# A change to a kernel

A Trainium2 kernel in Tile. Each change is traced through the code before it is run; then its result is given, and at the end why.

## The inputs

From the reference program:

~~~python
D_MODEL = 1024
BATCH = 1
SEQ = 512
DEPTH = 1
D_MIX = 2 * D_MODEL
D_ML = D_MIX // 2
N_ML_HEADS = 4
ML_HEAD_DIM = D_ML // N_ML_HEADS
QK_CONV = 4
ML_CHUNK = 128
D_CV = D_MIX - D_ML
CV_KERNEL = 31
N_IN = 2 * D_ML + D_ML + D_ML + 2 * N_ML_HEADS + 2 * D_CV
D_FF = ((8 * D_MODEL // 3 + 127) // 128) * 128
FFN_KERNEL = 3
N_MOD = 6
EPS = 1e-6
DEPTH_2 = 2
CHUNK = 64
Q_BLOCK = 128
N_MIXERS = 2
FOX_HEADS = 16
FOX_HEAD_DIM = D_MODEL // FOX_HEADS
HGRN_EXPAND = 128
HGRN_HEADS = D_MODEL // HGRN_EXPAND
HGRN_HEAD_DIM = HGRN_EXPAND
D_FF_2 = -(-8 * D_MODEL // (3 * 256)) * 256
N_FOX = (DEPTH_2 + 1) // 2
N_HGRN = DEPTH_2 // 2
_drawn_inputs = setup_inputs
def setup_inputs(seed=0):
    out = dict(first_inputs(seed))
    for name, value in second_inputs(seed + 1).items():
        if name != "x":
            out[name + "_2"] = value
    return out
def setup_inputs(seed=0):
    import zlib
    import numpy as np
    out = dict(_drawn_inputs(seed))
    spreads = {}
    factors = {'qk_conv_b': 8.0,
     'igate_b': 200.0,
     'cv_ln_b': 4.023,
     'ffn_conv_b': 3.252,
     'hgrn_gnorm_2': 133.042}
    for name, (base, spread) in spreads.items():
        noise = np.random.default_rng([zlib.crc32(name.encode()), seed]).standard_normal(out[name].shape)
        drawn = base * np.exp(spread * noise) if base else spread * noise
        out[name] = __import__('jax').numpy.asarray(drawn.astype(out[name].dtype))
    for name, factor in factors.items():
        out[name] = (out[name] * factor).astype(out[name].dtype)
    return out
~~~

## The kernel

This version passes the check below. Parts that the changes do not touch are left out, as marked.

~~~python
from contextlib import contextmanager
import numpy as np
import concourse.bass as bass
import concourse.tile as tile
from concourse import mybir
from concourse.masks import make_identity
F32 = mybir.dt.float32
F32R = mybir.dt.float32r
U8 = mybir.dt.uint8
AF = mybir.ActivationFunctionType
ALU = mybir.AluOpType
PSUM = bass.MemoryType.PSUM
T = 512
HALVES = (slice(0, 256), slice(256, 512))
D = 1024
KB = 8
NH = 4
CVK = 31
FFB = 22
CHUNKS = [(0, 8), (8, 7), (15, 7)]
FOXH = 16
EPS = 1e-6
_PCOLS = [
# ... lines 24 to 28 left out
PCOL = {}
# ... lines 30 to 33 left out
NP_ = _o
def cols(v):
    v = np.asarray(v)
    v = v.reshape(-1, v.shape[-1] // 128, 128)
    return np.ascontiguousarray(v.transpose(2, 0, 1)).reshape(128, -1)
def units(w, starts):
    kb = w.shape[0] // 128
    u = np.stack([w[:, s:s + 128].reshape(kb, 128, 128).transpose(1, 0, 2) for s in starts])
    return np.ascontiguousarray(u).reshape(len(starts), 128, kb * 128)
def units_tok(w, start):
    u = []
    for g in range(4):
        blk = w[:, start + g * 256:start + (g + 1) * 256].reshape(2, 4, 128, 256)
        u.append(blk.transpose(0, 2, 1, 3).reshape(2, 128, 1024))
    return np.ascontiguousarray(np.concatenate(u))
def seq(start, n):
    return [start + 128 * i for i in range(n)]
def layout(inp):
# ... lines 52 to 54 left out
    P = np.zeros((128, NP_), np.float32)
    def put(name, a):
        o, w = PCOL[name]
        P[:a.shape[0], o:o + w] = a
# ... lines 59 to 84 left out
    def ffn(tag, up, down, first, second):
        out["up" + tag] = units(up, [s for j in range(FFB) for s in (first + 128 * j, second + 128 * j)])
        for i, (c0, n) in enumerate(CHUNKS):
            out["dn%s%d" % (tag, i)] = units(down[c0 * 128:(c0 + n) * 128], seq(0, 8))
# ... lines 89 to 102 left out
class Weights:
    def __init__(self, k, names):
        self.k = k
        self.src = [(n, u) for n, order in names for u in order]
        self.raw = []
        self.done = self.taken = 0
        self.ready = []
    def load(self, upto):
        k = self.k
        while len(self.raw) < min(upto, len(self.src)):
            n, u = self.src[len(self.raw)]
            ap = k.A[n]
            t = k.wp.tile([128, 1024], F32, name="w", tag="w", bufs=k.bufs["w"])[:, 0:ap.shape[2]]
            k.nc.sync.dma_start(t, ap[u])
            self.raw.append(t)
    def split(self, upto):
        k, nc = self.k, self.k.nc
        while self.done < min(upto, len(self.src)):
            self.load(self.done + 1)
            raw = self.raw[self.done]
            size = raw.shape[1]
            wh = k.wp.tile([128, 1024], F32R, name="wh", tag="wh", bufs=k.bufs["wh"])[:, 0:size]
            nc.scalar.copy(wh, raw)
            wl = k.wp.tile([128, 1024], F32R, name="wl", tag="wl", bufs=k.bufs["wl"])[:, 0:size]
            k.V.tensor_sub(wl, raw, wh.bitcast(F32))
            self.ready.append((wh, wl))
            self.done += 1
    def take_blocks(self, tag):
        k = self.k
        self.load(self.done + 1)
        raw = self.raw[self.done]
        parts = []
        for i in range(2):
            src = raw[:, i * 512:(i + 1) * 512]
            parts.append(k.hilo(src, tag))
        self.done += 1
        self.taken += 1
        return Blocks([p[0] for p in parts]), Blocks([p[1] for p in parts])
    def take(self, n=128, ahead=2, load=True):
        self.split(self.taken + 1 + ahead)
        if load:
            self.load(self.taken + 1 + self.k.load_ahead)
        self.taken += 1
        v = lambda t: t.rearrange("p (k n) -> p k n", n=n)
        wh, wl = self.ready.pop(0)
        return v(wh), v(wl)
class Blocks:
    def __init__(self, tiles):
        self.tiles = tiles
    def __getitem__(self, at):
        return self.tiles[at[1] // 4][:, at[1] % 4 * 128:at[1] % 4 * 128 + 128]
class Out:
    def __init__(self, k):
        self.k, self.y, self.last = k, [None] * KB, {}
        self.ss = k.blk("ss")
    def square(self, m, hf):
        k = self.k
        c = slice(0, T) if hf is None else HALVES[hf]
        if m == KB - 1:
            self.last[hf] = k.tmp(shape=[128, 256])
            k.nc.scalar.activation(self.last[hf], self.y[m][:, c], AF.Square)
        else:
            k.square_acc(self.ss[:, c], self.y[m][:, c], m == 0)
    def r(self, hf):
        return self.k.rms(self.ss[:, HALVES[hf]], D, [self.last[hf]])
class Norm:
    def __init__(self, k, g, gn, name=None):
        self.k, self.g, self.gn, self.name = k, g, gn, name
        self.U, self.rb, self.n, self.done = [], {}, [0, 0], set()
        self.ss, self.last, self.box = None, {}, {"r": {}}
    def chain(self, out, hf):
        k = self.k
        yield
        r = out.r(hf)
        yield
        self.out = out
        self.rb[hf] = k.bcast(r)
        while self.n[hf] < KB:
            yield
            self.upto(self.n[hf] + 1, hf)
    def upto(self, n, hf):
        while self.n[hf] < min(n, KB):
            self.block(self.n[hf], hf)
            self.n[hf] += 1
            if self.n[hf] == KB:
                self.k.sides.append(self.pre(hf))
# ... lines 189 to 194 left out
        hi, lo = self.U[j][0][:, c], self.U[j][1][:, c]
        nc.scalar.activation(hi, x, AF.Copy, scale=s)
        k.V.scalar_tensor_tensor(lo, x, s, hi.bitcast(F32), op0=ALU.mult, op1=ALU.subtract)
# ... lines 198 to 204 left out
    def pre(self, hf):
        k, c = self.k, HALVES[hf]
        yield
        r = self.box["r"][hf] = k.rms(self.ss[:, c], D, [self.last[hf]])
        yield
        if "rb" not in self.box:
            self.box["rb"] = k.blk("rb")
        k.nc.scalar.copy(self.box["rb"][:, c], k.bcast(r))
        self.done.add(hf)
    def get(self, kb, hf):
        k = self.k
        while hf not in self.rb:
            k.slot()
        self.upto(kb + 2, hf)
        return self.U[kb]
    def finish(self):
        while len(self.done) < 2:
            self.k.slot()
        if self.name:
            self.k.dump(self.name, self.k.X)
class ModNorm:
    box = None
    def __init__(self, k, g, gain, shift):
        self.k, self.g, self.gain, self.shift = k, g, gain, shift
        self.U, self.rb, self.n, self.ss = [], {}, [0, 0], None
# ... lines 230 to 234 left out
        rb = k.bcast(r)
# ... lines 236 to 250 left out
        rb = k.tmp(shape=[128, 256])
        k.nc.scalar.copy(rb, k.bcast(r))
        self.rb[hf] = rb
# ... lines 254 to 269 left out
    def finish(self):
        self.k.dump("x1", self.k.X)
class Final:
    def __init__(self, k, g):
        self.k, self.g = k, g
    def chain(self, out, hf):
        k, c = self.k, HALVES[hf]
        yield
        r = out.r(hf)
        yield
        rb = k.bcast(r)
        o = k.out.rearrange("p (k t) -> p k t", k=KB)
        for j in range(KB):
            x = k.X[j][:, c]
            k.residual(x, out.y[j][:, c], rb, self.g[:, j:j + 1])
            k.nc.sync.dma_start(o[:, j, c], x)
class Kernel:
    def __init__(self, tc, A, out, dump=None, stop=None):
        self.tc, self.nc, self.A, self.out = tc, tc.nc, A, out
        self.dump_fn, self.stop = dump, stop
        self.V, self.PE = self.nc.vector, self.nc.tensor
        self.load_ahead = 5
        self.posts, self.sides = [], []
        self.waiting = []
        self.maxside, self.rate, self.credit = 2, 1.0, 0.0
    def dump(self, name, tiles):
        if self.dump_fn:
            self.dump_fn(self, name, tiles)
    def blk(self, tag, dt=F32, shape=None):
        return self.bp.tile(shape or [128, T], dt, name=tag, tag=tag, bufs=self.bufs[tag])
    def tmp(self, dt=F32, shape=None):
        return self.blk("t", dt, shape)
    def mm(self, shape=None):
        return self.pp.tile(shape or [128, T], F32, name="mm", tag="mm", bufs=4)
    def ax(self, shape=None):
        return self.pp.tile(shape or [128, T], F32, name="ax", tag="ax", bufs=4)
    def small(self, shape, dt=F32, tag="sm", bufs=6):
        return self.sp.tile(shape, dt, name=tag, tag=tag, bufs=bufs)
    def const(self, shape, name, dt=F32):
        return self.cp.tile(shape, dt, name=name, tag=name)
    def p(self, name, i=0, n=1):
        o, _ = PCOL[name]
        return self.par[:, o + i:o + i + n]
    def post(self, fn, lag=1):
        self.posts.append([lag, fn])
# ... lines 315 to 329 left out
    def fill(self, gen, late=1000000):
        p = self.tc.cur_priority
        self.tc.cur_priority = p + late
        for _ in gen:
            pass
        self.tc.cur_priority = p
    def side(self, gen):
        self.waiting.append(gen)
    def flush_posts(self):
        while self.posts:
            self.posts.pop(0)[1]()
    def drain(self):
        while self.sides or self.waiting:
            self.credit = 0.0
            self.slot()
        self.flush_posts()
    def mm3(self, ps, lhs, rhs, start, stop):
        (lh, ll), (rh, rl) = lhs, rhs
        mm = self.PE.matmul
        mm(ps, lh, rh, start=start, stop=False)
        mm(ps, lh, rl, start=False, stop=False)
        mm(ps, ll, rh, start=False, stop=stop)
    def unit(self, U, evac, lag=1):
        wh, wl = self.W.take()
        ps = self.mm()
        kb = wh.shape[1]
        for k in range(kb):
            self.mm3(ps, (wh[:, k], wl[:, k]), U[k], k == 0, k == kb - 1)
            if k in (2, 5) or k == kb - 1:
                if k == kb - 1:
                    self.post(lambda: evac(ps), lag)
                self.slot()
    def unit_tok(self, U, evac, lag=1):
        ws = [self.W.take(256), self.W.take(256)]
        mm = self.PE.matmul
        for tb in range(4):
# ... lines 366 to 377 left out
    def group(self, n, get, evacs, kb=KB, ahead=1):
        ws = [self.W.take(ahead=n - 1 + ahead if i == 0 else 0, load=i == 0) for i in range(n)]
        pss = [self.mm() for _ in range(n)]
        for k in range(kb):
            U = get(k)
            for (wh, wl), ps in zip(ws, pss):
                self.mm3(ps, (wh[:, k], wl[:, k]), U, k == 0, k == kb - 1)
            if k == kb - 1:
                for ps, ev in zip(pss, evacs):
                    self.post(lambda ps=ps, ev=ev: ev(ps), 0)
            self.slot()
    def group_halves(self, norm, evacs, extra=None):
# ... lines 390 to 392 left out
        for hf, c in enumerate(HALVES):
# ... lines 394 to 398 left out
            for e, (k, i) in enumerate(sorted(((k, i) for k in range(KB) for i in range(n)), key=key)):
                U = norm.get(k, hf)
# ... lines 401 to 408 left out
        for ps, ev in zip(pss, evacs):
# ... lines 410 to 424 left out
    def col_sums(self, ps, ss, more=()):
        src, n = [ss, *more], ps.shape[1]
        for i, a in enumerate(src):
            for tb in range(n):
                self.PE.matmul(ps[:, tb], a[:, tb * 128:(tb + 1) * 128], self.ones[:, 0:ps.shape[2]],
                               start=i == 0 and tb == 0, stop=i == len(src) - 1 and tb == n - 1)
    def rpow(self, v):
        r = self.small([128, v.shape[1]], tag="r")
        self.nc.gpsimd.tensor_tensor(r, v, self.neghalf[:, 0:v.shape[1]], op=ALU.pow)
        return r
    def bcast(self, r):
        n = r.shape[1]
        ps = self.ax([128, n * 128])
        for tb in range(n):
            self.PE.transpose(ps[:, tb * 128:(tb + 1) * 128], r[:, tb:tb + 1].to_broadcast([128, 128]), self.ident)
        return ps
    def rms(self, ss, n, more=()):
        tbs = ss.shape[1] // 128
        ps = self.ax([128, tbs, 128])
        self.col_sums(ps, ss, more)
        v = self.small([128, tbs], tag="v")
        self.V.tensor_scalar(v, ps[:, :, 0], 1.0 / n, EPS, op0=ALU.mult, op1=ALU.add)
        return self.rpow(v)
    def square_acc(self, ss, src, first):
        nc = self.nc
        if first:
            nc.scalar.activation(ss, src, AF.Square)
        else:
            sq = self.tmp(shape=list(src.shape))
            nc.scalar.activation(sq, src, AF.Square)
            self.V.tensor_add(ss, ss, sq)
    def hilo(self, src, tag, tag2=None):
        nc = self.nc
        hi, lo = self.blk(tag, F32R), self.blk(tag2 or tag, F32R)
        nc.scalar.copy(hi, src)
        self.V.tensor_sub(lo, src, hi.bitcast(F32))
        return hi, lo
    def setup(self):
        nc = self.nc
        self.par = self.const([128, NP_], "par")
        nc.sync.dma_start(self.par, self.A["par"])
        self.ident = self.const([128, 128], "ident")
        make_identity(nc, self.ident)
        self.identr = self.const([128, 128], "identr", F32R)
        self.V.tensor_copy(self.identr, self.ident)
        self.ones = self.const([128, 128], "ones")
        self.V.memset(self.ones, 1.0)
        self.neghalf = self.const([128, 16], "neghalf")
        self.V.memset(self.neghalf, -0.5)
    def load_x(self):
        X = []
        src = self.A["xT"].rearrange("p (k t) -> p k t", k=KB)
        for k in range(KB):
            t = self.blk("X")
            self.nc.sync.dma_start(t, src[:, k])
            X.append(t)
        return X
    def rows_hilo(self, src, tag):
        n = src.shape[0]
        hi, lo = self.blk(tag, F32R, [n, T]), self.blk(tag, F32R, [n, T])
        self.nc.scalar.copy(hi, src)
        self.V.tensor_sub(lo, src, hi.bitcast(F32))
        return hi, lo
    def row_bcast(self, rows, h):
        hi, lo = rows
        n = hi.shape[0]
        ps = self.ax()
        sel = self.identr[0:n, h:h + 1].to_broadcast([n, 128])
        self.PE.matmul(ps, sel, hi, start=True, stop=False)
        self.PE.matmul(ps, sel, lo, start=False, stop=True)
        return ps
    def ada_load(self, j):
        raw = [self.blk("H") for _ in range(4)]
        for i in range(4):
            self.nc.sync.dma_start(raw[i], self.A["ada0"][j][:, i * 512:(i + 1) * 512])
        return raw
    def ada_cols(self, ps, raw):
        for i in range(2):
            for k in range(KB):
                o = k % 2 * 256 + i * 128
                self.PE.matmul(ps[:, i], raw[k // 2][:, o:o + 128], self.cs[:, k:k + 1].to_broadcast([128, 128]),
                               start=k == 0, stop=k == KB - 1)
    def ada_acc(self, acc, raw, ks):
        for k in ks:
            a, src = acc[:, k % 2], raw[k // 2][:, k % 2 * 256:(k % 2 + 1) * 256]
            if k < 2:
                self.V.tensor_scalar(a, src, self.cs[:, k:k + 1], None, op0=ALU.mult)
            else:
                self.V.scalar_tensor_tensor(a, src, self.cs[:, k:k + 1], a, op0=ALU.mult, op1=ALU.add)
# ... lines 514 to 520 left out
        def work():
            for k in range(KB):
                src = raws[k]
                if k == 0:
                    self.V.tensor_scalar(acc, src, self.cs[:, 0:1], None, op0=ALU.mult)
                else:
                    self.V.scalar_tensor_tensor(acc, src, self.cs[:, k:k + 1], acc, op0=ALU.mult, op1=ALU.add)
                yield
        def fin():
            ps = self.ax([128, 4, 128])
            self.col_sums(ps, acc)
            self.V.tensor_add(m[:, i * 4:(i + 1) * 4], ps[:, :, 0], self.p("ada_b", 16 + i * 4, 4))
        self.fill(work(), 500000)
        return fin
    def start(self):
# ... lines 536 to 538 left out
        X = self.load_x()
# ... lines 540 to 548 left out
        self.V.scalar_tensor_tensor(self.cs, th, 1.0, half_c, op0=ALU.add, op1=ALU.mult)
# ... lines 550 to 558 left out
        def acc(j, part):
            if j < KB and j not in by_pe:
                if j not in accs:
                    accs[j] = self.tmp(shape=[128, 2, 256])
                self.ada_acc(accs[j], raws[j], range(part * 4, part * 4 + 4))
# ... lines 564 to 585 left out
        def low(j):
            t, hi = ms.pop(j)
            lo = self.blk("U", F32R)
            self.V.tensor_sub(lo, t, hi.bitcast(F32))
            U.append((hi, lo))
        def norm(j):
            if j < KB:
                self.V.tensor_mul(X[j], X[j], rb)
# ... lines 594 to 600 left out
        rb = self.tmp()
# ... lines 602 to 630 left out
            def run(part):
                for i, k in part:
                    wh, wl = ws[i]
                    self.mm3(pss[i], (wh[:, k], wl[:, k]), U[k], k == 0, k == KB - 1)
# ... lines 635 to 644 left out
    def first(self):
# ... lines 646 to 648 left out
        G, Y = [], []
        cvw = self.p("cv_dw_w", 0, 248)
        th_ = {}
        def ev_gt(j):
            def f(ps):
                th_[j] = self.tmp()
                nc.scalar.activation(th_[j], ps, AF.Tanh, scale=0.5)
            return f
# ... lines 657 to 674 left out
        def ev_a(j):
            def f(ps):
                g = self.blk("G")
                self.V.scalar_tensor_tensor(g, th_.pop(j), 1.0, ps, op0=ALU.add, op1=ALU.mult)
                G.append(g)
                self.fill(conv(j))
            return f
        for ps, ev in zip(pss, [ev_gt(0), ev_a(0), ev_gt(1), ev_a(1), ev_gt(2), ev_a(2)]):
# ... lines 683 to 690 left out
        V = [[self.blk("X") for _ in range(2)] for _ in range(4)]
        H = [None] * 8
        qk, tho = {}, {}
        def ev_qk(h, i):
            def f(ps):
                blk = (i // 2) * 8 + h * 2 + i % 2
                w = lambda j: self.p("qk_conv_w", j * 16 + blk)
                t = self.tmp()
                nc.scalar.activation(t, ps, AF.Identity, scale=w(3), bias=self.p("qk_conv_b", blk))
                for s in range(1, 4):
                    self.V.scalar_tensor_tensor(t[:, s:], ps[:, :T - s], w(3 - s), t[:, s:], op0=ALU.mult, op1=ALU.add)
                q = self.blk("Q")
                nc.scalar.activation(q, t, AF.Silu)
                qk[h, i] = q
            return f
        def ev_o(i):
            def f(ps):
                tho[i] = self.blk("Q")
                nc.scalar.activation(tho[i], ps, AF.Tanh, scale=0.5)
            return f
        def ev_v(h):
            def f(tb, ps):
                nc.scalar.copy(V[tb][h // 2][:, (h % 2) * 256:(h % 2) * 256 + 256], ps)
            return f
# ... lines 715 to 724 left out
        X = self.X = self.load_x()
        def ev_h(n):
            def f(ps):
                mix.y[n] = self.blk("Q")
                nc.scalar.copy(mix.y[n], ps)
            return f
        def getH(k):
            while H[k] is None:
                self.slot()
            return H[k]
# ... lines 735 to 748 left out
        def ev_y(n, ps, hf):
            c = slice(0, T) if hf is None else HALVES[hf]
            self.V.tensor_add(mix.y[n][:, c], mix.y[n][:, c], ps[:, c])
            mix.square(n, hf)
        def getY(k):
            while len(yhl) <= k:
                self.slot()
            return yhl[k]
        fins.pop(0)()
        fins.append(self.ada_part(mod, 4, "U", "U"))
        self.group(4, getY, [lambda ps, n=n: ev_y(n, ps, None) for n in range(4)])
        fins.pop(0)()
        fins.append(self.ada_part(mod, 5, "U", "U"))
        def modulation():
            yield
            yield
            for f in fins:
                f()
            fins.clear()
            yield
            self.V.tensor_mul(gm, g1, self.p("mix_post_g", 0, 8))
            self.V.scalar_tensor_tensor(gp2, sc2, 1.0, self.p("ffn_pre_g", 0, 8), op0=ALU.add, op1=ALU.mult)
        self.sides.append(modulation())
        self.tail(yhl, mix, ev_y, nxt)
        def ada_g2(j):
            if j in (2, 4):
                fins.append(self.ada_part(mod, 5 + j // 2, "G", "Q"))
            if j in (10, 12):
                fins.pop(0)()
            if j == 16:
                self.fox_setup()
                self.lower_bound()
                self.level_masks()
            if j == 12:
                self.V.tensor_mul(self.gm2, g2, self.p("ffn_post_g", 0, 8))
        return nxt, ada_g2
    def gate_chain(self, ps):
        nc = self.nc
        g8 = self.blk("Q", shape=[8, T])
        self.V.tensor_scalar(g8, ps, self.p("gate_b")[0:8], None, op0=ALU.add)
        F = self.blk("Q", shape=[8, T])
        yield
        yield from self.cum_logsig(F, g8, 8)
        yield
        selI = self.ident[0:8, 0:4]
        selF = self.const([8, 4], "selF")
        self.V.tensor_scalar(selF, self.ident[0:8, 4:8], -1.0, None, op0=ALU.mult)
        yield
        psA = self.ax([4, T])
        self.PE.matmul(psA, selI, g8, start=True, stop=False)
        self.PE.matmul(psA, selF, F, start=False, stop=True)
        psF = self.ax([4, T])
        self.PE.matmul(psF, self.ident[0:8, 4:8], F, start=True, stop=True)
        yield
        Ar = self.blk("Q", shape=[4, T])
        self.V.tensor_copy(Ar, psA)
        M = self.blk("Q", shape=[4, T])
        self.V.tensor_tensor_scan(M, Ar, Ar, 0.0, op0=ALU.max, op1=ALU.max)
# ... lines 807 to 809 left out
        self.V.tensor_scalar(negM, M, -1.0, None, op0=ALU.mult)
        self.negM = self.rows_hilo(negM, "rb")
        yield
        yield
        pc = self.ax([128, 2, 4, 4])
        for tb in range(4):
            ts = slice(tb * 128, (tb + 1) * 128)
            self.PE.matmul(pc[:, 0, tb], Ar[:, ts], self.ident[0:4, 0:4], start=True, stop=True)
            self.PE.matmul(pc[:, 1, tb], mt[:, ts], self.ident[0:4, 0:4], start=True, stop=True)
        yield
        self.acol = self.const([128, 4, 4], "acol")
        self.V.tensor_copy(self.acol, pc[:, 0])
        self.em2 = self.const([128, 4, 4], "em2")
        nc.scalar.activation(self.em2, pc[:, 1], AF.Exp, scale=-2.0)
        self.dump("gates", [Ar, mt])
    def ml_head(self, h, qk, V, tho, H):
# ... lines 826 to 829 left out
        self.dump("qk%d" % h, q + k)
        nb = self.row_bcast(self.negM, h)
        yield
        E = []
        for sb in range(4):
            n = T - sb * 128
            e = self.tmp()
            nc.scalar.activation(e[:, :n], nb[:, sb * 128:], AF.Exp, bias=self.acol[:, sb, h:h + 1])
            nc.gpsimd.affine_select(out=e[:, 0:128], in_=e[:, 0:128], pattern=[[1, 128]],
                                    compare_op=ALU.is_ge, fill=0.0, base=0, channel_multiplier=-1)
            E.append(e)
        def scores(sb):
            n = T - sb * 128
            s = self.ax()
            for d in range(2):
                self.PE.matmul(s[:, :n], k[d][:, sb * 128:(sb + 1) * 128], q[d][:, sb * 128:],
                               start=d == 0, stop=d == 1)
            return s
        def mul(sb, s):
            n = T - sb * 128
            self.V.scalar_tensor_tensor(E[sb][:, :n], s[:, :n], 1.0 / 16, E[sb][:, :n], op0=ALU.mult, op1=ALU.mult)
# ... lines 851 to 890 left out
        self.V.tensor_scalar(d2, d2, EPS, None, op0=ALU.mult)
        v = self.small([128, 4], tag="v")
        self.V.scalar_tensor_tensor(v, pc[:, 0:4, 0], 1.0 / 256, d2, op0=ALU.mult, op1=ALU.add)
        r = self.rpow(v)
        yield
        rb = self.bcast(r)
        yield
        rbs = self.tmp()
        nc.scalar.copy(rbs, rb)
        hn = []
        for e in range(2):
# ... lines 902 to 906 left out
        for e in range(2):
            hb = h * 2 + e
            t = hn[e]
            self.V.scalar_tensor_tensor(t, tho[hb], 1.0, t, op0=ALU.add, op1=ALU.mult)
            self.dump("h%d" % hb, [t])
            H[hb] = self.hilo(t, "H")
    def y_chain(self, Y, ys, out):
        nc = self.nc
        for _ in range(2):
            yield
        mu = self.ax()
        self.PE.matmul(mu, self.ones, ys, start=True, stop=True)
        vs = self.blk("ss")
        for j in range(8):
            yield
            self.V.scalar_tensor_tensor(Y[j], mu, -1.0 / D, Y[j], op0=ALU.mult, op1=ALU.add)
            if j < 7:
                self.square_acc(vs, Y[j], j == 0)
# ... lines 925 to 930 left out
        rb = self.blk("rb")
        nc.scalar.copy(rb, self.bcast(r))
        for j in range(8):
            yield
            t = self.tmp()
            self.V.scalar_tensor_tensor(t, Y[j], self.p("cv_ln_g", j), rb, op0=ALU.mult, op1=ALU.mult)
            nc.scalar.activation(t, t, AF.Silu, bias=self.p("cv_ln_b", j))
            self.dump("y%d" % j, [t])
            out.append(self.hilo(t, "G", "Y"))
    def cum_logsig(self, out, x, n):
        nc = self.nc
        a = self.tmp(shape=[n, T])
        self.V.scalar_tensor_tensor(a, x, -1.0, x, op0=ALU.mult, op1=ALU.max)
        yield
        nc.scalar.activation(a, a, AF.Exp, scale=-1.0)
        nc.scalar.activation(a, a, AF.Ln, bias=1.0)
        yield
        b = self.tmp(shape=[n, T])
        self.V.scalar_tensor_tensor(b, x, 0.0, a, op0=ALU.min, op1=ALU.subtract)
        for tb in range(4):
            ts = slice(tb * 128, (tb + 1) * 128)
            self.V.tensor_tensor_scan(out[:, ts], self.ones[0:n, :], b[:, ts],
                                      0.0 if tb == 0 else out[:, tb * 128 - 1:tb * 128],
                                      op0=ALU.mult, op1=ALU.add)
    def residual(self, x, y, rb, g):
        t = self.tmp(shape=list(x.shape))
        self.V.tensor_mul(t, y, rb)
        self.V.scalar_tensor_tensor(x, t, g, x, op0=ALU.mult, op1=ALU.add)
    def ffn(self, norm, nxt, beside=lambda j: None):
        nc = self.nc
        box = norm.box
        out = Out(self)
        acc = out.y
        s_ = {}
        def ev_g(j):
            def f(ps):
                s_[j] = s = self.tmp()
                if box is None:
                    t = self.ffn_conv(ps, FFB + j)
                else:
                    t = self.tmp()
                    self.V.tensor_mul(t, ps, box["rb"])
                nc.scalar.activation(s, t, AF.Silu)
                if box is not None:
                    self.V.tensor_mul(s, s, box["rb"])
            return f
        def ev_u(j, F):
            def f(ps):
                s = s_.pop(j)
                t = self.ffn_conv(ps, j) if box is None else ps
                self.V.tensor_mul(s, s, t)
                F.append(self.hilo(s, "H"))
            return f
        def ev_d(ci, m, ps, hf=None):
            c = slice(0, T) if hf is None else HALVES[hf]
            if ci == 0:
                acc[m] = self.blk("Y")
                nc.scalar.copy(acc[m], ps)
            else:
                self.V.tensor_add(acc[m][:, c], acc[m][:, c], ps[:, c])
            if ci == len(CHUNKS) - 1:
                out.square(m, hf)
        for ci, (c0, n) in enumerate(CHUNKS):
            F = []
# ... lines 995 to 1002 left out
            def getF(k):
                while len(F) <= k:
                    self.slot()
                return F[k]
            ev = lambda m: lambda ps, ci=ci: ev_d(ci, m, ps)
            self.group(2, getF, [ev(0), ev(1)], kb=n)
            last = ci == len(CHUNKS) - 1
            for m in range(2, 4 if last else 8):
                self.unit(F, ev(m))
            if last:
                self.tail(F, out, lambda m, ps, hf: ev_d(ci, m, ps, hf), nxt)
    def ffn_conv(self, ps, b):
        nc = self.nc
        t = self.tmp()
        w = lambda i: self.p("ffn_conv_w", i * 44 + b)
        nc.scalar.activation(t, ps, AF.Identity, scale=w(2), bias=self.p("ffn_conv_b", b))
        for s in (1, 2):
            self.V.scalar_tensor_tensor(t[:, s:], ps[:, :T - s], w(2 - s), t[:, s:], op0=ALU.mult, op1=ALU.add)
        return t
    def gains(self, layer, i):
        return self.p("norm_gains", (layer * 4 + i) * 8, 8)
    def proj_out(self, O, nxt):
        out = Out(self)
        def ev(m, ps, hf=None):
            c = slice(0, T) if hf is None else HALVES[hf]
            if out.y[m] is None:
                out.y[m] = self.blk("Y")
            self.nc.scalar.copy(out.y[m][:, c], ps[:, c])
            out.square(m, hf)
        def get(k):
            while O[k] is None:
                self.slot()
            return O[k]
        self.group(4, get, [lambda ps, m=m: ev(m, ps) for m in range(4)])
        self.drain()
        self.tail(O, out, ev, nxt)
    def fox(self, norm, nxt):
        nc = self.nc
        U, box = norm.U, norm.box
        wfh, wfl = self.wf
        V = [[self.blk("G") for _ in range(2)] for _ in range(4)]
        qs, ks, O = {}, {}, [None] * 8
        fl = self.ax([FOXH, T])
        def extra(k, u, c):
            self.mm3(fl[:, c], (wfh[:, k], wfl[:, k]), u, k == 0, k == 7)
        def ev_q(p):
            def f(ps):
                q = self.blk("Y")
                self.V.scalar_tensor_tensor(q, ps, -0.125, box["rb"], op0=ALU.mult, op1=ALU.mult)
                qs[p] = q
            return f
        def ev_k(p):
            def f(ps):
                k = self.blk("Y")
                self.V.tensor_mul(k, ps, box["rb"])
                ks[p] = k
            return f
        def ev_v(g):
            def f(tb, ps):
                nc.scalar.activation(V[tb][g // 2][:, (g % 2) * 256:(g % 2) * 256 + 256], ps, AF.Copy,
                                     scale=box["r"][tb // 2][:, tb % 2:tb % 2 + 1])
            return f
        self.group_halves(norm, [ev_q(0), ev_k(0), ev_q(1), ev_k(1)], extra=extra)
        self.maxside, self.rate = 2, 1.0
        self.side(self.fox_gate(fl, box))
        for p in range(8):
            if p % 2 == 0:
                self.unit_tok(U, ev_v(p // 2))
            if p >= 2:
                self.unit(U, ev_q(p))
                self.unit(U, ev_k(p))
            self.side(self.fox_pair(p, qs, ks, V, O))
        self.proj_out(O, nxt)
    def fox_gate(self, ps, box):
        fl = self.tmp(shape=[FOXH, T])
        self.V.tensor_mul(fl, ps, box["rb"][0:FOXH])
        self.V.tensor_scalar(fl, fl, self.p("fox_b")[0:FOXH], None, op0=ALU.add)
        C = self.tmp(shape=[FOXH, T])
        yield
        yield from self.cum_logsig(C, fl, FOXH)
        yield
        self.C = self.rows_hilo(C, "Q")
    def fox_pair(self, p, qs, ks, V, O):
        nc = self.nc
        mm = self.PE.matmul
        while p not in ks or getattr(self, "C", None) is None:
            yield
        q, k = qs[p], ks[p]
        nb = [self.row_bcast(self.C, 2 * p + b) for b in range(2)]
        yield
        cb = [self.blk("Q") for _ in range(2)]
        for b in range(2):
            nc.scalar.copy(cb[b], nb[b])
        e1 = self.blk("Q", shape=[128, 2, 256])
        e3, e2 = [self.tmp(), self.tmp()], [self.tmp(), self.tmp()]
        pr = [[e2[b][:, 384:], e1[:, b], e2[b][:, 0:384], e3[b]] for b in range(2)]
        sums = self.small([128, 2, 4], tag="sums")
        def logits(*tbs):
            L = [self.ax() for _ in range(2)]
            o, out = 0, []
            for tb in tbs:
                n = tb * 128
                for b in range(2):
                    hs = slice(b * 64, (b + 1) * 64)
                    mm(L[b][:, o:o + n + 128], q[hs, n:n + 128], k[hs, :n + 128], start=tb == tbs[0], stop=False)
                for b in range(2):
                    mm(L[b][:, o + n:o + n + 128], self.identr, self.maskr, start=False, stop=tb == tbs[-1])
                out.append([L[b][:, o:o + n + 128] for b in range(2)])
                o += n + 128
            return out
        def soft(tb, L):
            n = tb * 128 + 128
            for b in range(2):
                e = pr[b][tb]
                mn = self.small([128, 1], tag="mn")
                self.V.tensor_tensor_reduce(out=e, in0=L[b], in1=cb[b][:, :n], scale=1.0, scalar=3.0e38,
                                            op0=ALU.add, op1=ALU.min, accum_out=mn)
                nc.scalar.activation(e, e, AF.Exp, scale=-1.0, bias=mn, accum_out=sums[:, b, tb:tb + 1])
        L3 = logits(3)
        yield
        soft(3, L3[0])
        L2 = logits(2)
        yield
        soft(2, L2[0])
        L1 = logits(1, 0)
        yield
        soft(1, L1[0])
        soft(0, L1[1])
        rs = self.small([128, 2, 4], tag="rs")
        self.V.reciprocal(rs, sums)
        for tb in (3, 2, 0, 1):
            for b in range(2):
                self.V.tensor_scalar(pr[b][tb], pr[b][tb], rs[:, b, tb:tb + 1], None, op0=ALU.mult)
        yield
        yield
        def trans(bank, b, *tbs):
            o = 0
            for tb in tbs:
                for sb in range(tb + 1):
                    self.PE.transpose(bank[:, o:o + 128], pr[b][tb][:, sb * 128:(sb + 1) * 128], self.ident)
                    o += 128
            return bank
        T3 = [trans(self.ax(), b, 3) for b in range(2)]
        yield
        nc.scalar.copy(e3[0], T3[0])
        self.V.tensor_copy(e3[1], T3[1])
        T2 = [trans(self.ax(), b, 2, 0) for b in range(2)]
        yield
        nc.scalar.copy(e2[0], T2[0])
        self.V.tensor_copy(e2[1], T2[1])
        T1 = self.ax([128, 2, 256])
        for b in range(2):
            trans(T1[:, b], b, 1)
        yield
        nc.scalar.copy(e1, T1)
        yield
        po = self.ax()
        blocks = [(tb, sb) for tb in (3, 2, 0, 1) for sb in range(tb + 1)]
        for tb, sb in blocks:
            for b in range(2):
                h = 2 * p + b
                mm(po[b * 64:(b + 1) * 64, tb * 128:(tb + 1) * 128],
                   V[sb][h // 8][:, (h % 8) * 64:(h % 8 + 1) * 64], pr[b][tb][:, sb * 128:(sb + 1) * 128],
                   start=(tb, sb) == blocks[0], stop=(tb, sb) == blocks[-1])
        yield
        if self.dump_fn:
            t = self.tmp()
            nc.scalar.copy(t, po)
            self.dump("foxo%d" % p, [t])
        O[p] = self.hilo(po, "H")
    def lower_bound(self):
        nc = self.nc
        t = self.p("lb", 0, 24)
        row = lambda a, i: a[:, i * 8:(i + 1) * 8]
        mx = self.const([128, 8], "lbm")
        self.V.tensor_max(mx, row(t, 0), row(t, 1))
        self.V.tensor_max(mx, mx, row(t, 2))
        e = self.const([128, 24], "lbe")
        for i in range(3):
            self.V.tensor_sub(row(e, i), row(t, i), mx)
        nc.scalar.activation(e, e, AF.Exp)
        a = self.const([128, 8], "lba")
        self.V.tensor_add(a, row(e, 0), row(e, 1))
        s = self.const([128, 8], "lbs")
        self.V.tensor_add(s, a, row(e, 2))
        self.V.reciprocal(s, s)
        self.lb = self.const([128, 8], "lbv")
        self.V.tensor_mul(self.lb, a, s)
        self.oml = self.const([128, 8], "oml")
        self.V.tensor_scalar(self.oml, self.lb, -1.0, 1.0, op0=ALU.mult, op1=ALU.add)
    def level_masks(self):
        nc = self.nc
        m = self.const([128, 7, 64], "lmask", U8)
        for i, B in enumerate((64, 32, 16, 8, 4, 2, 1)):
            f = self.tmp(shape=[128, 64])
            nc.gpsimd.memset(f, 1.0)
            nn = 64 // B
            if nn > 1:
                v, pat = f.rearrange("p (n b) -> p n b", b=B), lambda s: [[s, nn], [0, B]]
            else:
                v, pat = f, lambda s: [[0, B]]
            nc.gpsimd.affine_select(out=v, in_=v, pattern=pat(-2 * B), compare_op=ALU.is_ge, fill=0.0,
                                    base=0, channel_multiplier=1)
            nc.gpsimd.affine_select(out=v, in_=v, pattern=pat(2 * B), compare_op=ALU.is_ge, fill=0.0,
                                    base=B - 1, channel_multiplier=-1)
            self.V.tensor_copy(m[:, i], f)
        self.lmask = m
    def fox_setup(self):
        nc = self.nc
        n = 8 * FOXH
        wf = self.blk("G", shape=[128, n])
        nc.sync.dma_start(wf, self.A["wff"])
        wfh, wfl = self.const([128, 8, FOXH], "wfh", F32R), self.const([128, 8, FOXH], "wfl", F32R)
        wfv = wf.rearrange("p (k n) -> p k n", n=FOXH)
        nc.scalar.copy(wfh, wfv)
        self.V.tensor_sub(wfl, wfv, wfh.bitcast(F32))
        self.wf = wfh, wfl
        maskb = self.tmp(shape=[128, 128])
        nc.gpsimd.memset(maskb, 0.0)
        nc.gpsimd.affine_select(out=maskb, in_=maskb, pattern=[[-1, 128]], compare_op=ALU.is_ge,
                                fill=1.0e30, base=0, channel_multiplier=1)
        self.maskr = self.const([128, 128], "maskr", F32R)
        nc.scalar.copy(self.maskr, maskb)
    def hgrn(self, norm, nxt):
        nc = self.nc
        U, box = norm.U, norm.box
        Fs, qs, gs, O = {}, {}, {}, [None] * 8
        V = [[None] * 2 for _ in range(4)]
        def ev_f(h):
            def f(ps):
                t = self.tmp()
                self.V.tensor_mul(t, ps, box["rb"])
                nc.scalar.activation(t, t, AF.Sigmoid)
                f = self.blk("G")
                self.V.tensor_scalar(f, t, self.oml[:, h:h + 1], self.lb[:, h:h + 1], op0=ALU.mult, op1=ALU.add)
                Fs[h] = f
            return f
        def ev_q(h):
            def f(ps):
                q = self.blk("Q")
                self.V.tensor_mul(q, ps, box["rb"])
                qs[h] = q
            return f
        def ev_g(h):
            def f(ps):
                g = self.blk("Q")
                self.V.tensor_mul(g, ps, box["rb"])
                nc.scalar.activation(g, g, AF.Silu)
                gs[h] = g
            return f
        def ev_v(g):
            def f(tb, ps):
                if V[tb][g // 2] is None:
                    V[tb][g // 2] = self.blk("Y")
                nc.scalar.activation(V[tb][g // 2][:, (g % 2) * 256:(g % 2) * 256 + 256], ps, AF.Copy,
                                     scale=box["r"][tb // 2][:, tb % 2:tb % 2 + 1])
            return f
        self.group_halves(norm, [ev_f(h) for h in range(4)])
        for h in range(4, 8):
            self.unit(U, ev_f(h))
        self.maxside, self.rate = 3, 1.1
        for h in range(8):
            self.side(self.hgrn_head(h, Fs, qs, gs, V, O))
            self.unit(U, ev_q(h))
            self.unit(U, ev_g(h))
            if h % 2 == 0:
                self.unit_tok(U, ev_v(h // 2))
        self.proj_out(O, nxt)
    def hgrn_head(self, h, Fs, qs, gs, V, O):
# ... lines 1272 to 1275 left out
        nc.scalar.activation(bl, kk, AF.Ln)
        self.V.tensor_scalar(kk, kk, -1.0, 1.0, op0=ALU.mult, op1=ALU.add)
        yield
        for tb in range(4):
            ts = slice(tb * 128, (tb + 1) * 128)
            self.V.tensor_tensor_scan(bl[:, ts], self.ones, bl[:, ts], 0.0, op0=ALU.mult, op1=ALU.add)
        while h not in qs:
            yield
        q = qs[h]
        mm = self.PE.matmul
        pd = self.ax()
        for i in range(4):
            ts = slice(i * 128, (i + 1) * 128)
            mm(pd[:, ts], kk[:, ts], q[:, ts], start=True, stop=True)
        Pd = self.tmp()
        i4 = lambda a: a.rearrange("p (i n) -> p i n", n=128)
        def factors(B):
            v = lambda a: a.rearrange("p (n two b) -> p n two b", two=2, b=B)
            nn = T // (2 * B)
            bm = v(bl)[:, :, 0, B - 1:B].to_broadcast([128, nn, B])
            W = self.tmp()
            self.V.tensor_sub(v(W)[:, :, 0], bm, v(bl)[:, :, 0])
            self.V.tensor_sub(v(W)[:, :, 1], v(bl)[:, :, 1], bm)
            nc.scalar.activation(W, W, AF.Exp)
            return W
        def mult(B, W):
            v = lambda a: a.rearrange("p (n two b) -> p n two b", two=2, b=B)
            self.V.tensor_mul(v(W)[:, :, 0], v(W)[:, :, 0], v(kk)[:, :, 0])
            self.V.tensor_mul(v(W)[:, :, 1], v(W)[:, :, 1], v(q)[:, :, 1])
        def prod(W):
            ps = self.ax()
            for i in range(4):
                ts = slice(i * 128, (i + 1) * 128)
                mm(ps[:, ts], W[:, ts], W[:, ts], start=True, stop=True)
            return ps
        def put(li, B, ps):
            half = lambda a: a.rearrange("p (i n two b) -> p i n two b", i=4, two=2, b=B)[:, :, :, 1]
            self.V.copy_predicated(half(Pd), self.lmask[:, li].rearrange("p (n b) -> p n b", b=B)[:, None]
                                           .to_broadcast([128, 4, 64 // B, B]), half(ps))
        Bs = (64, 32, 16, 8, 4, 2, 1)
        W = factors(Bs[0])
        yield
        self.V.tensor_tensor(i4(Pd), i4(pd), self.ident[:, None, :].to_broadcast([128, 4, 128]), op=ALU.mult)
        ps = None
        for li, B in enumerate(Bs):
# ... lines 1321 to 1326 left out
            W = Wn
            yield
        tile_ = lambda a, i: a[:, i * 128:(i + 1) * 128]
        tot = lambda i: bl[:, i * 128 + 127:i * 128 + 128]
        EL, ER = self.tmp(), self.tmp()
        for i in range(3):
            nc.scalar.activation(tile_(EL, i), tile_(bl, i), AF.Exp, scale=-1.0, bias=tot(i))
        nc.scalar.activation(ER[:, 0:384], bl[:, 128:], AF.Exp)
        et = self.small([128, 2], tag="et")
        nc.scalar.activation(et[:, 0:1], tot(1), AF.Exp)
        nc.scalar.activation(et[:, 1:2], tot(2), AF.Exp)
        put(6, 1, ps)
        yield
# ... lines 1340 to 1347 left out
        po2 = self.ax([128, 2, 256])
        for i, l in enumerate((3, 1)):
            for j, r in enumerate((1, 3)):
                mm(po2[:, i, j * 128:(j + 1) * 128], tile_(EL, l), tile_(ER, r), start=True, stop=True)
        yield
        P1 = EL[:, 0:256].rearrange("p (i n) -> p i n", i=2)
        nc.scalar.copy(P1, po1)
        P2 = ER.rearrange("p (i n) -> p i n", i=2)
        nc.scalar.copy(P2, po2)
        yield
        while V[3][h // 4] is None or h not in gs:
            yield
        po = self.ax()
        vs = lambda s: V[s][h // 4][:, (h % 4) * 128:(h % 4 + 1) * 128]
        for i in range(4):
            mm(tile_(po, i), vs(i), tile_(Pd, i), start=i == 0, stop=False)
        mm(tile_(po, 1), vs(0), P1[:, 0], start=False, stop=False)
        mm(tile_(po, 3), vs(2), P1[:, 1], start=False, stop=False)
        mm(po[:, 256:], vs(0), P2[:, 0], start=False, stop=False)
        mm(po[:, 256:], vs(1), P2[:, 1], start=False, stop=True)
        yield
        sq = self.tmp()
# ... lines 1370 to 1375 left out
        rbs = self.tmp()
        nc.scalar.copy(rbs, rbo)
        o = self.tmp()
        self.V.scalar_tensor_tensor(o, po, self.p("gnorm"), rbs, op0=ALU.mult, op1=ALU.mult)
# ... lines 1380 to 1382 left out
    def run(self):
        tc, nc = self.tc, self.nc
        self.bufs = {"w": 3, "wh": 4, "wl": 4, "X": 8, "U": 16, "Y": 8, "G": 8, "Q": 8, "H": 16, "t": 8, "rb": 2, "ss": 3, "wg": 1, "wgs": 2}
        every = lambda n: [(n, range(self.A[n].shape[0]))]
        some = lambda n, a, b: [(n, range(a, b))]
        names = every("wglu")
        for h in range(NH):
            names += some("wqk", 4 * h, 4 * h + 4) + some("wv", 2 * h, 2 * h + 2) + some("wo", 2 * h, 2 * h + 2)
        names += every("woh") + every("woy")
        def ffn(tag):
            out = []
            for i, (c0, n) in enumerate(CHUNKS):
                out += some("up" + tag, 2 * c0, 2 * (c0 + n)) + every("dn%s%d" % (tag, i))
            return out
# ... lines 1397 to 1408 left out
        with tc.tile_pool(name="cp", bufs=1) as self.cp, tc.tile_pool(name="sp", bufs=8) as self.sp, \
                tc.tile_pool(name="bp", bufs=1) as self.bp, tc.tile_pool(name="wp", bufs=1) as self.wp, \
                tc.tile_pool(name="pp", bufs=1, space=PSUM) as self.pp, tc.manual_schedule(engines={mybir.EngineType.PE, mybir.EngineType.SP}):
# ... lines 1412 to 1433 left out
def kernel(**inputs):
    import concourse.bacc as bacc
    from concourse.bass_utils import run_bass_kernel_spmd
    arrays = layout(inputs)
    nc = bacc.Bacc("TRN2", target_bir_lowering=False, num_devices=1)
    A = {n: nc.dram_tensor("in_" + n, a.shape, F32, kind="ExternalInput").ap() for n, a in arrays.items()}
    out = nc.dram_tensor("out_0_dram", (128, KB * T), F32, kind="ExternalOutput").ap()
    with tile.TileContext(nc) as tc:
        Kernel(tc, A, out).run()
    r = run_bass_kernel_spmd(nc, [{"in_" + n: a for n, a in arrays.items()}], core_ids=[0])
    y = np.asarray(r.results[0]["out_0_dram"]).reshape(128, KB, T)
    return np.ascontiguousarray(y.transpose(2, 1, 0)).reshape(1, T, D)
~~~

## The check

Each version is built for the chip and then run in the instruction-level simulator with its race detector on. The run must end, and the outputs must be finite and agree with the reference within bounds. A version can fail by a data race, a semaphore race, a deadlock, NaN or inf, wrong values, a read of memory that it has not written, or a refusal by the build. The simulator fills memory that was never written with NaN and refuses most reads of bytes that still belong to an earlier tile. Tile gives a tile its slot at its first write; tiles of one tag take their slots in the order in which the code first writes them, while other ready work may be reordered; a deadlock over slots is found when the kernel is built.

## Change 1, to the kernel above

~~~diff
--- before.py
+++ after.py
@@ -1045,17 +1045,26 @@
         fl = self.ax([FOXH, T])
         def extra(k, u, c):
             self.mm3(fl[:, c], (wfh[:, k], wfl[:, k]), u, k == 0, k == 7)
+        half = lambda b: slice(b * 64, (b + 1) * 64)
         def ev_q(p):
             def f(ps):
-                q = self.blk("Y")
-                self.V.scalar_tensor_tensor(q, ps, -0.125, box["rb"], op0=ALU.mult, op1=ALU.mult)
-                qs[p] = q
+                v = self.blk("Q")
+                self.V.scalar_tensor_tensor(v, ps, -0.125, box["rb"], op0=ALU.mult, op1=ALU.mult)
+                qs[p] = [self.blk("Y", F32R) for _ in range(2)]
+                for b, q in enumerate(qs[p]):
+                    nc.scalar.copy(q[half(b)], v[half(b)])
+                    self.V.tensor_sub(q[half(1 - b)], v[half(b)], q[half(b)].bitcast(F32))
             return f
         def ev_k(p):
             def f(ps):
-                k = self.blk("Y")
-                self.V.tensor_mul(k, ps, box["rb"])
-                ks[p] = k
+                v = self.blk("Q")
+                self.V.tensor_mul(v, ps, box["rb"])
+                hi, lo = [self.blk("Y", F32R) for _ in range(2)], self.blk("Q", F32R)
+                for b, k in enumerate(hi):
+                    nc.scalar.copy(k[half(b)], v[half(b)])
+                    nc.scalar.copy(k[half(1 - b)], v[half(b)])
+                    self.V.tensor_sub(lo[half(b)], v[half(b)], k[half(b)].bitcast(F32))
+                ks[p] = hi, lo
             return f
         def ev_v(g):
             def f(tb, ps):
@@ -1074,25 +1083,27 @@
             self.side(self.fox_pair(p, qs, ks, V, O))
         self.proj_out(O, nxt)
     def fox_gate(self, ps, box):
+        nc = self.nc
         fl = self.tmp(shape=[FOXH, T])
         self.V.tensor_mul(fl, ps, box["rb"][0:FOXH])
         self.V.tensor_scalar(fl, fl, self.p("fox_b")[0:FOXH], None, op0=ALU.add)
-        C = self.tmp(shape=[FOXH, T])
+        Z = self.tmp(shape=[64, T])
+        self.V.memset(Z, 0.0)
+        C = Z[0:FOXH]
         yield
         yield from self.cum_logsig(C, fl, FOXH)
         yield
-        self.C = self.rows_hilo(C, "Q")
+        rows = self.blk("Q", F32R, [64, T])
+        nc.scalar.copy(rows, Z)
+        self.V.tensor_sub(rows[32:32 + FOXH], C, rows[0:FOXH].bitcast(F32))
+        self.C = rows
     def fox_pair(self, p, qs, ks, V, O):
         nc = self.nc
         mm = self.PE.matmul
         while p not in ks or getattr(self, "C", None) is None:
             yield
-        q, k = qs[p], ks[p]
-        nb = [self.row_bcast(self.C, 2 * p + b) for b in range(2)]
-        yield
-        cb = [self.blk("Q") for _ in range(2)]
-        for b in range(2):
-            nc.scalar.copy(cb[b], nb[b])
+        q, (k, kl) = qs[p], ks[p]
+        sel = [self.selc[:, h:h + 1].to_broadcast([64, 128]) for h in (2 * p, 2 * p + 1)]
         e1 = self.blk("Q", shape=[128, 2, 256])
         e3, e2 = [self.tmp(), self.tmp()], [self.tmp(), self.tmp()]
         pr = [[e2[b][:, 384:], e1[:, b], e2[b][:, 0:384], e3[b]] for b in range(2)]
@@ -1103,21 +1114,20 @@
             for tb in tbs:
                 n = tb * 128
                 for b in range(2):
-                    hs = slice(b * 64, (b + 1) * 64)
-                    mm(L[b][:, o:o + n + 128], q[hs, n:n + 128], k[hs, :n + 128], start=tb == tbs[0], stop=False)
-                for b in range(2):
+                    hs, out_ = slice(b * 64, (b + 1) * 64), L[b][:, o:o + n + 128]
+                    mm(out_, q[b][:, n:n + 128], k[b][:, :n + 128], start=tb == tbs[0], stop=False)
+                    mm(out_, q[b][hs, n:n + 128], kl[hs, :n + 128], start=False, stop=False)
+                    mm(out_, sel[b], self.C[:, :n + 128], start=False, stop=False)
                     mm(L[b][:, o + n:o + n + 128], self.identr, self.maskr, start=False, stop=tb == tbs[-1])
                 out.append([L[b][:, o:o + n + 128] for b in range(2)])
                 o += n + 128
             return out
         def soft(tb, L):
-            n = tb * 128 + 128
             for b in range(2):
                 e = pr[b][tb]
                 mn = self.small([128, 1], tag="mn")
-                self.V.tensor_tensor_reduce(out=e, in0=L[b], in1=cb[b][:, :n], scale=1.0, scalar=3.0e38,
-                                            op0=ALU.add, op1=ALU.min, accum_out=mn)
-                nc.scalar.activation(e, e, AF.Exp, scale=-1.0, bias=mn, accum_out=sums[:, b, tb:tb + 1])
+                self.V.tensor_reduce(out=mn, in_=L[b], axis=mybir.AxisListType.X, op=ALU.min)
+                nc.scalar.activation(e, L[b], AF.Exp, scale=-1.0, bias=mn, accum_out=sums[:, b, tb:tb + 1])
         L3 = logits(3)
         yield
         soft(3, L3[0])
@@ -1221,6 +1231,8 @@
         nc.gpsimd.memset(maskb, 0.0)
         nc.gpsimd.affine_select(out=maskb, in_=maskb, pattern=[[-1, 128]], compare_op=ALU.is_ge,
                                 fill=1.0e30, base=0, channel_multiplier=1)
+        self.selc = self.const([64, FOXH], "selc", F32R)
+        self.V.tensor_add(self.selc, self.ident[0:64, 0:FOXH], self.ident[0:64, 32:32 + FOXH])
         self.maskr = self.const([128, 128], "maskr", F32R)
         nc.scalar.copy(self.maskr, maskb)
     def hgrn(self, norm, nxt):
~~~

### Trace

1. Hunks in order.
   - `ev_q`: one "Y" tile becomes a "Q" scratch `v` plus two F32R "Y" tiles.
   - `ev_k`: one "Y" tile becomes "Q" scratch `v`, two "Y" tiles `hi` and one "Q" tile `lo`.
   - `fox_gate`: `C` becomes rows 0:16 of a zeroed "t" tile `Z` [64, T]. One "Q" tile `rows` [64, T] replaces the pair from `rows_hilo`.
   - `fox_pair`: `nb` (two "ax" banks), `cb` (two "Q") and one `yield` go; `sel` views of `selc` arrive.
   - `logits`: three matmuls per head and `tb` before the mask, all in `L[b]`.
   - `soft`: `tensor_reduce` and an Exp that reads PSUM.
   - `fox_setup`: constant `selc` [64, 16] F32R.

2. `ev_q` bytes. With b=0, `half(0)` is 0:64. The copy writes `q[0:64]` as the rounded high part, and the subtraction writes `q[64:128]` from `v[0:64]` and `q[0:64]`. With b=1, the copy writes 64:128 and the subtraction writes 0:64 from inputs starting at 64. Both inputs of each subtraction start in one quadrant, so the vector engine's two-input hang rule does not apply. Every byte of both tiles is written before a matmul reads them.

3. `ev_k` bytes. `k[half(b)]` and `k[half(1 - b)]` both receive the rounded `v[half(b)]`; `lo[0:64]` comes from b=0 and `lo[64:128]` from b=1. The 128-row product `q[b]` by `k[b]` therefore gives hi·hi + lo·hi, and `q[b][hs]` by `kl[hs]` adds hi·lo. For b=1, `hs` is 64:128, where `q[1]` holds its high part. The three-term split is complete for both heads.

4. Are the gate rows defined and correct? `self.V.memset(Z, 0.0)` covers 64 rows; `cum_logsig` writes rows 0:16 through `C`. The copy writes all 64 rows of `rows`, then the subtraction overwrites 32:48 with the low part. `selc` is `ident[0:64, 0:16]` plus `ident[0:64, 32:48]`: column h has ones at rows h and 32+h. For h=5 the product is row 5 plus row 37, which is high plus low. Rows 16:32 and 48:64 are zero and meet zero weights. The value added equals the old `cb`, so no NaN and no wrong bias follows.

5. Accumulation flags. `logits(3)` starts at the first matmul with `start=tb == tbs[0]` and covers 512 columns of one bank. In `logits(1, 0)` the tb=1 start covers columns 0:256 and clears the whole bank's bits. At tb=0, the first matmul at columns 256:384 has no start, finds clear bits and overwrites; the next three add. The mask goes to the last 128 columns of each block. The PSUM page's clear-then-overwrite rule supports these sums when the writes land in order.

6. `soft`. The reduction has one PSUM input and writes `mn` [128, 1]. Exp computes exp(mn − L), as before, and the masked 1e30 gives zero. It reads `L[b]` after the reduction produced `mn`, so within one block's `soft` these two engines do not read the bank together. `e` is fully written before the normalisation. These operands close.

7. Can "Y" run out? Pairs 0 and 1 now use 4 + 4 = 8 of the 8 slots, where the old code used 4. `ev_q(2)` waits for pair 0's logits. Between them stand the p=2 `unit_tok`, then the six slots of the next two units; in `fox_pair` the three logits calls come in its first three steps after the gate. The mm tag has four banks, which lets the PE run on past one blocked evacuation. How many side steps a slot takes is in `slot` and part of `unit_tok`, which are left out, so a cycle cannot be constructed. In "Q", `rows` persists; each pair keeps `lo` and later `e1`, while `cb` is gone. No printed line requires more than eight of them together. This question stays open as a possibility, not a finding.

8. Can the new matmuls share a bank safely? Write out the PE stream for tb=3.
   - b=0: rows 0:128; then `q[0][0:64]` by `kl[0:64]`; then `sel[0]` by `self.C`, rows 0:64; then mask, rows 0:128.
   - b=1: rows 0:128 into `L[1]`; then `q[1][64:128]` by `kl[64:128]` into `L[1]`; then `sel[1]` by `self.C`, both at rows 0:64, also into `L[1]`; then mask.

   For b=0 both 64-row products use the row tile at 0, and the MATMULs there follow each other through the same rows. For b=1 they use two different 64-row tiles, at 64 and then 0, back to back, with the same 512 output columns and all four quadrants of one bank.

9. Does anything order that b=1 pair? Both are TensorE instructions, and the scheduler leaves such a pair to queue order. The Trainium skill's page on TensorE states that matmuls in different row groups overlap with starts about 4 ns apart, while a 512-column stream takes over 200 ns. Its order of completion means that the later one ends later; it does not keep their streams apart. The page on PSUM states that different row tiles may not access one bank at the same time, that software has to synchronise them, and that two such writes in one tiling mode and one bank × quadrant raise a collision at four columns or more. Here there are 512. No semaphore wait and no full-array matmul stands between the two lines; the accumulation dependence on `L[1]` is between two instructions of the same engine.

10. Did the former arrangement have this? The removed loop wrote `q[hs]` at row 0 into `L[0]` and at row 64 into `L[1]`, separate banks; the full-array mask matmuls followed in a second loop. At tb=0 of `logits(1, 0)`, the same tile returned to the same bank after those. The old bias was added by the vector engine from `cb`, so no row-0 product entered `L[1]`. The conflict is thus new. It recurs for tb=2, 1 and 0 in each of eight pairs (256 columns at tb=1, 128 at tb=0).

11. Remaining places. `selc` is written in `fox_setup` before `fox` uses it and adds 64 bytes per partition. `q`, `k`, `kl`, `sel` and `self.C` are all F32R, so each product's two operands agree in type. `rows[32:48]` starts at a quadrant boundary. Nothing here is refused by a printed rule.

12. Weighing. Values, initialisation and flags close. The "Y" tag is tight, and a slot cycle at build time is possible but depends on omitted scheduling. The row-tile conflict in `L[1]` follows from printed lines at the first `logits(3)` of pair 0 and does not depend on the schedule of other engines, since PE order is manual. It is a PSUM bank conflict between two unsynchronised writes. The forecast is a data race report; the remaining doubts are whether the simulator models the overlap and whether the slots hold.

Verdict before the run: it fails with a data race (chance of passing: 27 in 100).

### Result

The version failed with a data race.

~~~text
PsumBankConflict: PSUM bank conflict (core 0): PE WRITE(ax_7683) and the earlier PE WRITE(ax_7683) both use PSUM bank 3, partitions 0-31, and nothing orders them: the earlier instruction is PE instruction #4274 and engine PE is only synchronized with PE instructions through #4256. PSUM collision: two Tensor Engine matmuls from different row tiles (stationary operands at SBUF partitions 64 and 0, tiling mode 64x128) write the same PSUM bank quadrant (partitions 0-127 and 0-127) without ordering. The PE array runs different row tiles of one tiling mode concurrently; on trn2 this is NRT error 1004 (PSUM_COLLISION) at 4 or more fp32 columns per matmul and silently wrong sums at 1-2 columns.
Prior Instruction I-7689 :  PE Matmult out=[dt.float32@ax_7683_set:[[512, 128], [1, 512]]] in=[dt.float32r@Q_7481_set+32768:[[512, 64], [1, 512]], dt.float32r@Y_7472_set+33152:[[512, 64], [1, 128]]] start_tensor_calc=False stop_tensor_calc=False tile_size=(64, 128) tile_position=(64, 0) 
Current Instruction I-7690 :  PE Matmult out=[dt.float32@ax_7683_set:[[512, 128], [1, 512]]] in=[dt.float32r@Q_7609_set:[[512, 64], [1, 512]], dt.float32r@selc_6132_set+1:[[16, 64], [0, 128]]] start_tensor_calc=False stop_tensor_calc=False tile_size=(64, 128) tile_position=(0, 0) 
~~~

## Trying a fix

Steps 8 and 9 found this: bank 3 holds `L[1]`, #4274 (I-7689) is `q[1][hs]` by `kl[hs]` at row 64, and I-7690 is `sel[1]` by `self.C` at row 0. Widening the gate product to 128 rows leaves no second 64-row tile in the bank.

~~~diff
--- before.py
+++ after.py
@@ -1088,5 +1088,5 @@
         self.V.tensor_mul(fl, ps, box["rb"][0:FOXH])
         self.V.tensor_scalar(fl, fl, self.p("fox_b")[0:FOXH], None, op0=ALU.add)
-        Z = self.tmp(shape=[64, T])
+        Z = self.tmp(shape=[128, T])
         self.V.memset(Z, 0.0)
         C = Z[0:FOXH]
@@ -1094,5 +1094,5 @@
         yield from self.cum_logsig(C, fl, FOXH)
         yield
-        rows = self.blk("Q", F32R, [64, T])
+        rows = self.blk("Q", F32R, [128, T])
         nc.scalar.copy(rows, Z)
         self.V.tensor_sub(rows[32:32 + FOXH], C, rows[0:FOXH].bitcast(F32))
@@ -1104,5 +1104,5 @@
             yield
         q, (k, kl) = qs[p], ks[p]
-        sel = [self.selc[:, h:h + 1].to_broadcast([64, 128]) for h in (2 * p, 2 * p + 1)]
+        sel = [self.selc[:, h:h + 1].to_broadcast([128, 128]) for h in (2 * p, 2 * p + 1)]
         e1 = self.blk("Q", shape=[128, 2, 256])
         e3, e2 = [self.tmp(), self.tmp()], [self.tmp(), self.tmp()]
@@ -1232,6 +1232,6 @@
         nc.gpsimd.affine_select(out=maskb, in_=maskb, pattern=[[-1, 128]], compare_op=ALU.is_ge,
                                 fill=1.0e30, base=0, channel_multiplier=1)
-        self.selc = self.const([64, FOXH], "selc", F32R)
-        self.V.tensor_add(self.selc, self.ident[0:64, 0:FOXH], self.ident[0:64, 32:32 + FOXH])
+        self.selc = self.const([128, FOXH], "selc", F32R)
+        self.V.tensor_add(self.selc, self.ident[:, 0:FOXH], self.ident[:, 32:32 + FOXH])
         self.maskr = self.const([128, 128], "maskr", F32R)
         nc.scalar.copy(self.maskr, maskb)
~~~

In `L[1]` only `kl[hs]` at row 64 uses a 64-row tile; in `L[0]` only row 0 does. The gate product becomes full-array, like the mask that followed row-64 products in the passing kernel. Added rows are zero in both `rows` and `selc`, so sums are unchanged. Free sizes and tile counts stay, and the failing version already got past the build's slot check. What remains is a hidden fault in later F32R products or value bounds, which weighs little. Chance of passing: 88 in 100.

The patched version passed the check.

The run confirms that the reported pair was the fault and that no second one lay behind it in the check; the patched version was not run on a chip. It cures the fault: all four products of both heads stay in `logits`, and no added wait serves as the fix. It gives up the 64-row form of the gate product, which now uses the whole array for b=0 too, where nothing conflicted.

## Why change 1 failed

The deciding rule is on the PSUM page of the Trainium skill: different row tiles of one tiling mode may not write one bank quadrant at the same time, and queue order on the tensor engine does not keep them apart.

Before the change the row tiles 0 and 64 wrote separate banks, `L[0]` and `L[1]`, and the vector engine added the bias from `cb`.

A chip would be harmed too: the PSUM page measured error 1004 at four or more fp32 columns.

The trace in hindsight. The forecast before the first run was right, and steps 8 and 9 decided it. Step 7's six slots are loose: `unit` posts `ev_q(2)` with lag 1 before the third slot of the first unit, so the printed lines do not put all six slots before it. Step 7 rested on the left-out `slot` and on part of `unit_tok`, and left a slot cycle open. The patched version takes the same number of "Y", "Q" and "t" tiles, with only partition counts raised from 64 to 128, and it builds and passes, which settles that doubt. The message names one conflict, so it neither confirms nor denies the recurrences that step 10 lists.

To carry over. When two partial-row matmuls write the same PSUM bank and partition quadrant, whether or not they accumulate and whether or not they touch the same columns, compare the row tiles of their stationary operands. If these are different row tiles of one tiling mode with nothing ordering them, same-engine issue order does not protect the bank.
